# A change to a kernel

A Trainium2 kernel in raw Bass. Each change is traced through the code before it is run; then its result is given, and at the end why.

## The inputs

From the reference program:

~~~python
D_MODEL = 1024
BATCH = 1
SEQ = 512
DEPTH = 1
CHUNK = 64
N_META = 16
Q_BLOCK = 128
HEAD_DIM = 64
ROPE_DIM = HEAD_DIM // 4
ROPE_THETA = 500000.0
SB_HEADS = 8
DSA_HEADS = 8
KV_LATENT = 128
NOPE_DIM = HEAD_DIM - ROPE_DIM
IDX_HEADS = 8
IDX_DIM = 64
TOPK_MAX = 256
N_GROUPS = 4
EXP_PER_GROUP = 8
N_EXPERTS = N_GROUPS * EXP_PER_GROUP
TOP_E = 2
D_EXPERT = 512
EXPERT_BLOCK = 128
NORM_EPS = 1e-6
SB_W = SB_HEADS * HEAD_DIM
DSA_W = DSA_HEADS * HEAD_DIM
SPLITS = (SB_W, SB_W, SB_W, DSA_W, KV_LATENT, ROPE_DIM, IDX_HEADS * IDX_DIM, IDX_DIM, IDX_HEADS, D_MODEL, D_MODEL)
IN_WIDTH = 3 * SB_W + DSA_W + KV_LATENT + ROPE_DIM + IDX_HEADS * IDX_DIM + IDX_DIM + IDX_HEADS + 2 * D_MODEL
D_MIX = D_MODEL
CONV_CH = D_MIX // 2
CONV_GROUPS = 8
CONV_K = 3
N_HEADS = 8
N_KV_HEADS = 2
ATTN_WIDTH = N_HEADS * HEAD_DIM
KV_WIDTH = N_KV_HEADS * HEAD_DIM
IN_WIDTH_2 = 3 * CONV_CH + ATTN_WIDTH + 2 * KV_WIDTH
WINDOW = 128
BLOCK = 128
N_BUCKETS = 32
MAX_DISTANCE = 128
def setup_inputs(seed=0):
    out = dict(first_inputs(seed))
    for name, value in second_inputs(seed + 1).items():
        if name != "x":
            out[name + "_2"] = value
    return out
def setup_inputs(seed=0):
    import zlib
    import numpy as np
    out = dict(_drawn_inputs(seed))
    spreads = {}
    factors = {'b_group': 2.943,
     'b_router': 2.982,
     'q_norm_g_2': 4.786,
     'k_norm_g_2': 4.656,
     'sinks_2': 200.0}
    for name, (base, spread) in spreads.items():
        noise = np.random.default_rng([zlib.crc32(name.encode()), seed]).standard_normal(out[name].shape)
        drawn = base * np.exp(spread * noise) if base else spread * noise
        out[name] = jnp.asarray(drawn.astype(out[name].dtype))
    for name, factor in factors.items():
        out[name] = (out[name] * factor).astype(out[name].dtype)
    return out
~~~

## The kernel

This version passes the check below. Parts that the changes do not touch are left out, as marked.

~~~python
import numpy as np
import concourse.bass as bass
from concourse import mybir
from concourse.alu_op_type import AluOpType as ALU
from contextlib import ExitStack
from functools import partial
F32 = mybir.dt.float32
# ... lines 8 to 13 stand in the diff
META = 16
OUTSIDE = 4096
TK = T + META
EPS = 1e-6
class Steps:
    def __init__(self, sem, by):
        self.sem, self.by, self.n, self.at, self.total = sem, by, 0, {}, None
    def __call__(self, *name):
        self.n += self.by
        if name:
            if self.total is None:
# ... lines 25 to 29 left out
    def __getitem__(self, name):
        name = name if isinstance(name, tuple) else (name,)
        return self.sem, 1 if self.total is None else self.at[name]
    def now(self):
        return self.sem, self.n
    def end(self):
        return self.sem, 1 if self.total is None else self.total
# ... lines 37 to 39 left out
    def then_inc(self, sem, value):
        return self
# ... lines 42 to 46 left out
    def wait_ge(self, sem, value):
        if value > self.seen.get(id(sem), 0):
            self.seen[id(sem)] = value
            if not self.counting:
                self.eng.wait_ge(sem, value)
# ... lines 52 to 87 left out
ARENA = 53200
# ... lines 89 to 92 left out
O_WORK = 47360
# ... lines 94 to 102 left out
class Stage:
    def __init__(self, counter, name, engines):
        has = engines.split()
        self.pe = counter(name + "_pe") if "pe" in has else None
        self.ac = counter(name + "_act") if "ac" in has else None
        self.dv = counter(name + "_dve") if "dv" in has else None
        self.po = counter(name + "_pool") if "po" in has else None
    def all(self):
        return [x for x in (self.pe, self.ac, self.dv, self.po) if x is not None]
# ... lines 112 to 119 left out
def build(nc, A, ctx):
    with nc.sbuf_tensor("arena", [128, ARENA], F32) as AR:
        pass
    PS = ctx.enter_context(nc.psum_tensor("psum", [128, 8, 512], F32))
# ... lines 124 to 130 left out
    def alias(off, words):
        if (off, words) not in names:
            with ExitStack() as before:
                if off:
                    before.enter_context(nc.sbuf_tensor(f"before_{off}_{words}", [128, off], F32))
                with nc.sbuf_tensor(f"rounded_{off}_{words}", [128, words], F32R) as r:
                    names[off, words] = r
        return names[off, words]
    def parts(tensor, a):
        return tensor[:, :].rearrange("p (s a b) -> p s a b", s=2, a=a)
    def at(off, n):
# ... lines 142 to 147 stand in the diff
                eng.wait_ge(*made.end())
    XT = at3(O_XT, 8, TK)
    CST = at(O_CST, C_N)
    VEC = at(O_CST + C_N, V_N)
    SMALL = O_CST + C_N + V_N
    assert SMALL <= O_WORK
    IDENT = CST[:, C_ID:C_ID + 128]
# ... lines 155 to 158 left out
    IO = CST[:, C_IOTA:C_IOTA + 128]
# ... lines 160 to 165 left out
    OW = O_WORK
# ... lines 167 to 193 left out
    MT = at3(OW + 3 * TK, 8, META)
    COS = at(OW + TK, TK)
    SIN = at(OW + 2 * TK, TK)
    T1 = at(OW + 3 * TK, TK)
    T2 = at(OW + 4 * TK, TK)
# ... lines 199 to 210 left out
    def fetch(sp, slot, off, src, *name):
        sp.dma_start(out=at(off, src.shape[1] if len(src.shape) == 2 else 4096), in_=src).then_inc(*ring[slot](*name))
# ... lines 213 to 242 left out
    def norm1_ac(ac):
# ... lines 244 to 252 left out
        for k in range(8):
            ac.activation(u_part(k, 0), XT[:, k, :], ACT.Copy, scale=gain(k)).then_inc(*N1.ac("upper", k))
        ac.wait_ge(*d_in.end())
    def norm1_dv(dv):
# ... lines 257 to 262 left out
        for k in range(8):
            dv.wait_ge(*N1.ac["upper", k])
            dv.scalar_tensor_tensor(u_part(k, 1), XT[:, k, :], gain(k), u_part(k, 0).bitcast(F32), ALU.mult, ALU.subtract).then_inc(
                *N1.dv("lower", k))
        dv.wait_ge(*d_in.end())
    def mean_dv(dv):
# ... lines 269 to 273 left out
        dv.reciprocal(RN, RN).then_inc(*N1.dv("scale"))
        dv.wait_ge(*N1.dv["scale"])
# ... lines 276 to 286 left out
    WSP1 = [alias(o_kh, 2048), alias(o_kmb, 2048), alias(OW + 6 * TK, 2048)]
    SWAP = CST[:, C_SWAP:C_SWAP + 128]
    CHUNKS = 18
    UR = at3(OW + 6 * TK, 8, 128)
# ... lines 291 to 304 left out
    def proj_sp(sp):
        sp.wait_ge(*P.dv["split", 3])
        fetch(sp, 0, 0, A["wp1"][2], "wp1", 2)
        sp.wait_ge(*P.dv["split", 7])
        fetch(sp, 1, RING, A["wp1"][3], "wp1", 3)
        sp.wait_ge(*P.dv["split", 11])
# ... lines 311 to 314 left out
        sp.wait_ge(*P.dv["split", 15])
# ... lines 316 to 319 left out
        sp.wait_ge(*P.dv["split", 17])
# ... lines 321 to 337 left out
    def split_upper(ac, i):
        raw, there = proj_raw(i)
        ac.wait_ge(*there)
        if i >= 3:
            ac.wait_ge(*P.pe["chunk", i - 3])
        ac.activation(parts(WSP1[i % 3], 8)[:, 0], raw, ACT.Copy).then_inc(*P.ac("split", i))
    def split_lower(dv, i):
        raw, there = proj_raw(i)
        v = parts(WSP1[i % 3], 8)
        dv.wait_ge(*there)
        dv.wait_ge(*P.ac["split", i])
        dv.tensor_tensor(v[:, 1], raw, v[:, 0].bitcast(F32), ALU.subtract).then_inc(*P.dv("split", i))
    def proj_pe(pe):
        bank = [None] * 8
# ... lines 352 to 355 left out
        def project(j, b, hs, base):
            pe.wait_ge(*P.dv["split", j])
# ... lines 358 to 390 left out
        bank[6] = bank[7] = N1.dv["mean"]
# ... lines 392 to 404 left out
        bank[4] = bank[5] = P.dv["ckt"]
        project(17, 6, FULL, 0)
        bank[6] = bank[7] = P.dv["kk raw"]
# ... lines 408 to 414 left out
        bank[1] = P.dv["ckv", 0]
        pe.transpose(PS[0:16, 2, 0:128], CKT[:, 512:528], IDENT).then_inc(*P.pe("ckv", 1))
        bank[2] = P.dv["ckv", 1]
# ... lines 418 to 433 left out
        bank[0] = P.dv["wi"]
# ... lines 435 to 480 left out
    def proj_dv(dv):
# ... lines 482 to 487 left out
        def pair(x):
# ... lines 489 to 581 left out
    S = Stage(counter, "stick", "pe ac dv po")
# ... lines 583 to 639 left out
        bank = [None] * 8
# ... lines 641 to 690 left out
        ac.activation(e, e, ACT.Exp, scale=-1.0).then_inc(*S.ac())
        ac.wait_ge(*S.ac.now())
        ac.activation(e, e, ACT.Ln, bias=1.0).then_inc(*S.ac(*name))
# ... lines 694 to 763 left out
        po.affine_select(out=x, in_=x, pattern=[[1, 128]], compare_op=ALU.is_gt, fill=0.0,
                         base=0, channel_multiplier=-1).then_inc(*S.po(*name))
# ... lines 766 to 805 left out
        bank = [None] * 8
# ... lines 807 to 909 left out
        before = None
# ... lines 911 to 978 left out
        before = None
# ... lines 980 to 1046 left out
    def split_up(ac, i):
        raw, there, kk = up_raw(i)
# ... lines 1049 to 1052 left out
    def split_rest(dv, i):
        raw, there, kk = up_raw(i)
# ... lines 1055 to 1235 left out
    PLACES = [(5, O_TEMP + RING), (4, O_TEMP), (1, RING), (7, o_free), (0, 0), (2, 2 * RING), (3, 3 * RING), (6, o_w2x), (8, o_utok)]
# ... lines 1237 to 1240 left out
    def fetch_expert(sp, i):
        s, off = PLACES[i % 9]
# ... lines 1243 to 1294 left out
    def route_ac(ac):
# ... lines 1296 to 1300 left out
        for n in range(4):
            b = (4, 0, 6, 4)[n]
            ac.wait_ge(*R.pe["token", n])
            ac.activation(UTOK[:, n, :].rearrange("p (a b) -> p a b", a=2), PS[:, b:b + 2, :], ACT.Copy,
                          scale=RN4[:, n:n + 1]).then_inc(*R.ac("token", n))
# ... lines 1306 to 1323 left out
        def own():
            dv.wait_ge(*R.dv.now())
# ... lines 1326 to 1450 left out
        po.indirect_dma_start(out=XR[g % 2], out_offset=None, in_=xu,
                              in_offset=bass.IndirectOffsetOnAxis(ap=XI[:, g:g + 1].bitcast(U32), axis=0),
                              bounds_check=T - 1, oob_is_err=False).then_inc(*d_x[g % 2]("x", g))
    def store_y(po, s, x, inc):
        po.indirect_dma_start(out=yb, out_offset=bass.IndirectOffsetOnAxis(ap=YI[:, s:s + 1].bitcast(U32), axis=0),
                              in_=YS[x], in_offset=None, bounds_check=4 * T + 127, oob_is_err=False).then_inc(*inc)
# ... lines 1457 to 1755 left out
    X = XT[:, :, META:TK]
# ... lines 1757 to 1810 left out
        def own():
            dv.wait_ge(*FN.dv.now())
# ... lines 1813 to 1840 left out
        def own():
            dv.wait_ge(*FN.dv.now())
# ... lines 1843 to 1860 left out
        dv.tensor_tensor(W2[:, 12:16], W2[:, 4:8], W2[:, 8:12], ALU.mult).then_inc(*FN.dv("both"))
# ... lines 1862 to 1879 left out
        for p, last in ((1, 1), (2, 5), (3, 9)):
            sp.wait_ge(*F.dv["w", last])
            fetch(sp, p % 2, (p % 2) * RING, A["win2"][p], "win2", p)
        for p, last in ((0, 13), (1, 17)):
# ... lines 1884 to 1888 left out
    def splits_ac(ac):
        made = [0]
        def ahead(j):
            while made[0] < min(j, 26):
                i = made[0]
                made[0] += 1
                raw, there = mix_raw(i)
# ... lines 1896 to 1900 left out
    def splits_dv(dv):
        made = [0]
        def ahead(j):
            while made[0] < min(j, 26):
                i = made[0]
                made[0] += 1
                raw, there = mix_raw(i)
# ... lines 1908 to 1917 left out
    def mix_pe(pe):
        final_pe(pe)
        before = [None] * 8
# ... lines 1921 to 2006 left out
        def scales(r):
            if r:
                pe.wait_ge(*F.dv["normed", r - 1])
            pe.wait_ge(*F.dv["scale", r])
            for n in range(4):
                over_heads(pe, 1, n, RR[:, 2 * n:2 * n + 2])
            for j in range(4):
                ins = over_heads(pe, 2, j, RR[:, 8 + 2 * j:10 + 2 * j])
            ins.then_inc(*F.pe("scale", r))
        for i in range(12):
            project(6 + i, 4 + i % 2)
            before[4 + i % 2] = F.ac["uc", i // 3] if i % 3 == 0 else F.dv["uc" if i % 3 == 1 else "yc", i // 3]
            if i == 0:
                pe.wait_ge(*F.dv["k scale"])
# ... lines 2021 to 2038 left out
        def there(k):
# ... lines 2040 to 2046 left out
        before[3] = F.dv["score", 3]
# ... lines 2048 to 2055 left out
        before[0], before[1], before[2], before[6] = F.dv["mean", 3], F.dv["normed", 3], F.dv["normed", 3], F.ac["y square", 3]
        for i in range(8):
# ... lines 2058 to 2063 left out
            for k in ks:
                pe.wait_ge(*there(k))
# ... lines 2066 to 2074 left out
    def mix_ac(ac):
# ... lines 2076 to 2083 left out
        for j in range(4):
            ahead(5 + j)
            if j == 2:
                ac.wait_ge(*F.dv["k mean"])
                ac.activation(W1[:, 32:40], W1[:, 32:40], ACT.Sqrt, scale=64.0).then_inc(*F.ac("k root"))
# ... lines 2089 to 2120 left out
        def normed(r):
            ac.wait_ge(*F.dv["normed", r])
            for y in range(2):
                ac.activation(parts(YZ[y], 2)[:, 0, :, 128 * r:128 * r + 128], YT2[:, 2 * y:2 * y + 2, 128 * r:128 * r + 128],
                              ACT.Copy).then_inc(*F.ac("y split", r, y))
        def conv_split(i):
# ... lines 2127 to 2131 left out
            ac.activation(parts(HCR[i], 2)[:, 0], YC[:, 2 * i:2 * i + 2, :], ACT.Copy).then_inc(*F.ac("conv split", i))
        for i in range(12):
            ahead(9 + i)
            if i == 0:
                ac.wait_ge(*F.dv["q mean"])
                ac.activation(W1[:, 0:32], W1[:, 0:32], ACT.Sqrt, scale=64.0).then_inc(*F.ac("q root"))
# ... lines 2138 to 2169 left out
    def mix_dv(dv):
        ahead = splits_dv(dv)
        def own():
            dv.wait_ge(*F.dv.now())
# ... lines 2174 to 2186 left out
        dv.reciprocal(RQK[:, 32:40], W1[:, 32:40]).then_inc(*F.dv("k scale"))
        ahead(7)
        dv.memset(UC[:, :, 0:2], 0.0).then_inc(*F.dv("edge"))
        dv.wait_ge(*F.pe["k scale"])
        dv.scalar_tensor_tensor(K2, K2, GQK, PS[:, 2, :], ALU.mult, ALU.mult).then_inc(*F.dv("keys"))
        ahead(8)
        def score(n):
            kc0, nk = width(n)
            sc = S8[:, :, 128 * kc0:256]
            dv.wait_ge(*F.dv["q scale"])
# ... lines 2197 to 2221 left out
        def means(r):
# ... lines 2223 to 2227 left out
            dv.reciprocal(RR, RW).then_inc(*F.dv("scale", r))
        def normed(r):
            dv.wait_ge(*F.pe["scale", r])
# ... lines 2231 to 2236 left out
        def split(r):
            for y in range(2):
                v = parts(YZ[y], 2)[:, :, :, 128 * r:128 * r + 128]
                dv.wait_ge(*F.ac["y split", r, y])
                dv.tensor_tensor(v[:, 1], YT2[:, 2 * y:2 * y + 2, 128 * r:128 * r + 128], v[:, 0].bitcast(F32),
                                 ALU.subtract).then_inc(*(F.dv("y split", r) if y else F.dv()))
        def conv_split(i):
            v = parts(HCR[i], 2)
            dv.wait_ge(*F.ac["conv split", i])
            dv.tensor_tensor(v[:, 1], YC[:, 2 * i:2 * i + 2, :], v[:, 0].bitcast(F32), ALU.subtract).then_inc(
                *F.dv("conv split", i))
        dv.wait_ge(*d_bias.end())
        for i in range(12):
            j = i // 3
            ahead(9 + i)
            if i == 0:
# ... lines 2253 to 2255 left out
                dv.reciprocal(RQK[:, 0:32], W1[:, 0:32]).then_inc(*F.dv("q scale"))
# ... lines 2257 to 2275 left out
            if i in SCALES:
                split(SCALES[i])
# ... lines 2278 to 2285 left out
        split(2)
        means(3)
        normed(3)
        split(3)
# ... lines 2290 to 2300 left out
    H2 = at3(OW, 8, T)
# ... lines 2302 to 2304 left out
    DT, SMALL_T = 320, 64
    gd = nc.dram_tensor("gd", [128, 32, DT, 4], F32, kind="Internal").ap()
# ... lines 2307 to 2314 left out
    SV = at(o, 1024).rearrange("p (n h k) -> p n h k", n=4, h=16); o += 1024
    SI = at(o, 1024).rearrange("p (n h k) -> p n h k", n=4, h=16); o += 1024
    SF = at(o, 1024).rearrange("p (n h k) -> p n h k", n=4, h=16); o += 1024
    CU, CV = at3(o, 4, 64), at3(o + 256, 4, 64); o += 512
    O_EQ = o
# ... lines 2320 to 2337 stand in the diff
    IDXT = at(o, 64); o += 64
    PXS2 = at(o, SMALL_T); o += SMALL_T
    IDX2 = at(o, SMALL_T); o += SMALL_T
    assert o <= ARENA
# ... lines 2342 to 2350 stand in the diff
    WQH = [alias(O_TEMP, 1024), alias(O_EQ + 3072, 1024)]
    o = O_TEMP + 9216 + 5 * 1024
    FU = [o, 0, 2048, 2 * RING, 2 * RING + 2048, 3 * RING, 3 * RING + 2048, RING]
    assert o + 2048 <= 2 * O_TEMP
    FUH = [alias(x, 1024) for x in FU]
    FUL = [alias(x + 1024, 1024) for x in FU]
    FP = [at(RING + 2048 + DT * i, DT) for i in range(6)] + [at(DT * i, DT) for i in range(2)]
    es = nc.dram_tensor("es", [128, 8 * DT], F32, kind="Internal").ap()
# ... lines 2359 to 2381 left out
    def keys_sp(sp):
# ... lines 2383 to 2397 left out
        sp.dma_start(out=es[:, 0:6 * DT], in_=at(RING + 2048, 6 * DT)).then_inc(*d_es())
        sp.wait_ge(*Y.ac["out", 7])
        sp.dma_start(out=es[:, 6 * DT:8 * DT], in_=at(0, 2 * DT)).then_inc(*d_es())
    def keys_pe(pe):
# ... lines 2402 to 2412 left out
        pe.wait_ge(*N3.dv["scale"])
        over_rows(pe, 4, RR[:, 0:4]).then_inc(*N3.pe("scale"))
# ... lines 2415 to 2433 left out
        for u in range(8):
# ... lines 2435 to 2440 left out
            for k in range(8):
                hv = query_rows(k)[:, :, 0:DT]
                for i, (x, y) in enumerate(THREE):
                    ins = pe.matmul(PS[:, u % 3, 0:DT], w[x][:, k, :], hv[:, y, :], k == 0 and i == 0, k == 7 and i == 2)
# ... lines 2445 to 2447 left out
    def out_first(ac, u):
        ac.wait_ge(*Y.pe["product", u])
        ac.activation(FP[u], PS[:, u % 3, 0:DT], ACT.Copy).then_inc(*Y.ac("out", u))
    def keys_ac(ac):
# ... lines 2452 to 2467 left out
        for k in range(8):
            ac.wait_ge(*N3.dv["out", k])
            ac.activation(query_rows(k)[:, 0], H2[:, k, :], ACT.Identity, bias=MOD[:, 24 + k:25 + k]).then_inc(*Y.ac("rows", k))
            if k == 3:
                query_split(1)
        for k in range(8):
            ac.wait_ge(*K.dv["rows", k])
            ac.activation(H2[:, k, :], H2[:, k, :], ACT.Identity, bias=MOD[:, 24 + k:25 + k]).then_inc(*N3.ac("shift", k))
# ... lines 2476 to 2493 left out
    def pair_sums(eng, h, inc):
        va, vb = SV[:, :, 2 * h, :], SV[:, :, 2 * h + 1, :]
        eng.tensor_tensor(CU[:, :, 0:16], va[:, :, 0:1].to_broadcast([128, 4, 16]), vb, ALU.add).then_inc(*inc(False))
        for a0, a1, w, c in ((1, 4, 8, 16), (4, 8, 4, 40)):
            m = a1 - a0
            eng.tensor_tensor(CU[:, :, c:c + m * w].rearrange("p n (a b) -> p n a b", a=m),
                              va[:, :, a0:a1].unsqueeze(3).to_broadcast([128, 4, m, w]),
                              vb[:, :, 0:w].unsqueeze(2).to_broadcast([128, 4, m, w]), ALU.add).then_inc(*inc(False))
        eng.tensor_tensor(CU[:, :, 56:64], va[:, :, 8:16], vb[:, :, 0:1].to_broadcast([128, 4, 8]), ALU.add).then_inc(*inc(True))
    def keys_dv(dv):
        def own():
            dv.wait_ge(*K.dv.now())
        def sums(h):
            own()
            pair_sums(dv, h, lambda last: K.dv())
# ... lines 2509 to 2511 left out
        def top16(items, *name):
            own()
            for src, _, v, _ in items:
                dv.max(v[:, 0:8], src).then_inc(*K.dv())
            own()
            for src, _, v, x in items:
                dv.max_index(x[:, 0:8].bitcast(U32), v[:, 0:8], src).then_inc(*K.dv())
            for src, tmp, v, _ in items:
                dv.match_replace(tmp, v[:, 0:8], src, -3.0e38).then_inc(*K.dv())
# ... lines 2521 to 2524 left out
            for k, (_, tmp, v, x) in enumerate(items):
                dv.max_index(x[:, 8:16].bitcast(U32), v[:, 8:16], tmp).then_inc(
# ... lines 2527 to 2530 left out
        dv.reciprocal(RR[:, 0:4], RW[:, 0:4]).then_inc(*N3.dv("scale"))
        dv.wait_ge(*N3.pe["scale"])
# ... lines 2533 to 2535 left out
        for k in range(8):
            dv.wait_ge(*Y.ac["rows", k])
            dv.scalar_tensor_tensor(query_rows(k)[:, 1], H2[:, k, :], MOD[:, 24 + k:25 + k], query_rows(k)[:, 0].bitcast(F32),
                                    ALU.add, ALU.subtract).then_inc(*K.dv("rows", k))
# ... lines 2540 to 2551 left out
        dv.tensor_copy(SF, SI.bitcast(U32)).then_inc(*K.dv("index"))
        wait_all(dv, K)
    def keys_po(po):
        def query_rest(c):
            po.wait_ge(*Y.ac["wq", c])
            po.tensor_tensor(query_lower(c)[:, :], query_raw(c), WQH[c % 2][:, :].bitcast(F32), ALU.subtract).then_inc(
                *Y.po("wq", c))
        def first_rest(u):
            po.wait_ge(*Y.ac["upper", u])
            po.tensor_tensor(FUL[u][:, :], at(FU[u] + 1024, 1024), FUH[u][:, :].bitcast(F32), ALU.subtract).then_inc(
                *Y.po("lower", u))
        def sums(h):
            po.wait_ge(*K.dv["best", 2 * h + 1])
            pair_sums(po, h, lambda last: Y.po("sums", h) if last else Y.po())
# ... lines 2566 to 2578 left out
    G = Stage(counter, "gather", "pe ac dv po")
# ... lines 2580 to 2584 left out
    GG_W = 2 * DT + SMALL_T
    assert FB + 8 * DT <= FB + 3072 == 15360
# ... lines 2587 to 2589 left out
    H2R = at3(o, 8, DT)
    GSL = [o + 4 * DT * i for i in range(2)]; o += 8 * DT
# ... lines 2592 to 2597 left out
    HSR = [alias(o + 4 * DT * i, 4 * DT) for i in range(4)]; o += 16 * DT
# ... lines 2599 to 2602 left out
    assert o <= O_IT
    GGR = [alias(x, GG_W) for x in slots]
    o = OW
    GE = [at(o + DT * i, DT) for i in range(3)]; o += 3 * DT
    H2T = at(o, 1024); o += 1024
    H2T2 = at(o, 1024); o += 1024
    QUARTER_OF = [0, 0, 0, 1, 1, 2, 2, 3, 3, 0, 0, 0, 0, 0]
# ... lines 2610 to 2616 stand in the diff
    CHOICE = {1: 0, 2: 32}
    EARLY_SPLIT = QUADS - 4
    EXPS, PICK, TURN, ROWS_AT = 0, (9, 10, 11, 12), 20, 75
    def chosen_in(q4):
        n = max(n for n in CHOICE if CHOICE[n] <= q4)
        return n, q4 - CHOICE[n]
    def tile_of(q4):
        return min(q4 // 32, 2)
    def g_of(m):
        w = 4 * QUADS_OF[m]
# ... lines 2627 to 2648 stand in the diff
        turn(0)
        pe.wait_ge(*Y.ac["out", 7])
# ... lines 2651 to 2664 stand in the diff
                    turn(n)
    def gather_ac(ac):
        def exps(n):
            ac.wait_ge(*G.dv["px", n])
            ac.activation(PX, PX, ACT.Exp).then_inc(*G.ac("px", n))
# ... lines 2670 to 2696 stand in the diff
                    for q in range(4):
# ... lines 2698 to 2704 stand in the diff
                if step == EXPS:
                    exps(n)
                if q4 == ROWS_AT:
                    ac.wait_ge(*d_hl["h"])
                    ac.wait_ge(*G.dv["number", 2])
                    for y in range(4):
                        ac.activation(hs_parts(y)[:, 0], H2R[:, 2 * y:2 * y + 2, :], ACT.Copy).then_inc(*G.ac("h", y))
    def gather_dv(dv):
        io = PS[:, 6, 0:128]
        io16 = io[:, 0:16].unsqueeze(1).unsqueeze(1).to_broadcast([128, 4, 16, 16])
        def own():
            dv.wait_ge(*G.dv.now())
        def choice(n):
            if n == 2:
                own()
                dv.tensor_tensor(PXS.rearrange("p (h k) -> p h k", h=8), TV[:, 3], TV[:, 3, :, 0:1].to_broadcast([128, 8, 16]),
                                 ALU.subtract).then_inc(*G.dv("pxs"))
                dv.tensor_copy(SF3, SF[:, 3]).then_inc(*G.dv())
            ti = TI[:, n].bitcast(U32)
            eq = EQ if n else EQ_FIRST
            own()
            dv.tensor_tensor(PX, TV[:, n], TV[:, n, :, 0:1].to_broadcast([128, 8, 16]), ALU.subtract).then_inc(*G.dv("px", n))
            own()
            dv.tensor_scalar(PI[3].bitcast(U32), ti, 3, None, ALU.logical_shift_right).then_inc(*G.dv())
            dv.tensor_scalar(PI[1].bitcast(U32), ti, 2, None, ALU.logical_shift_right).then_inc(*G.dv())
            yield
            own()
            dv.tensor_copy(PI[0], PI[3].bitcast(U32)).then_inc(*G.dv())
            dv.tensor_copy(PI[1], PI[1].bitcast(U32)).then_inc(*G.dv())
            dv.tensor_copy(PI[2], ti).then_inc(*G.dv())
            yield
# ... lines 2736 to 2739 left out
            yield
# ... lines 2741 to 2745 left out
            yield
# ... lines 2747 to 2750 left out
            yield
# ... lines 2752 to 2754 left out
            dv.tensor_tensor(PI[1], PI[2], PI[1], ALU.subtract).then_inc(*G.dv())
            yield
            dv.wait_ge(*G.ac["px", n])
            own()
            dv.tensor_reduce(SMX, PX, AX, ALU.add).then_inc(*G.dv())
            own()
            dv.reciprocal(SMX, SMX).then_inc(*G.dv())
            yield
# ... lines 2763 to 2768 stand in the diff
                                 ALU.is_equal).then_inc(*G.dv("eq", n, s, h))
                yield
            if n:
                yield
                yield
            for s, h in PARTS:
                if n or s or h:
                    dv.wait_ge(*G.po["eq", n, s, h])
                else:
                    own()
                    dv.tensor_tensor(eq[s][:, h:h + 4], eq[s][:, h:h + 4], own_indices(n, s, h), ALU.mult).then_inc(*G.dv())
                own()
# ... lines 2781 to 2786 stand in the diff
                own()
                dv.tensor_copy(NUM2.bitcast(U32), NUMF).then_inc(*G.dv("idx", n))
                dv.tensor_copy(PX2, PX.rearrange("p h k -> p (h k)")).then_inc(*G.dv("px2"))
# ... lines 2790 to 2825 stand in the diff
                next(following, None)
                if q4 == ROWS_AT:
                    dv.wait_ge(*d_hl["h"])
                    for y in range(4):
                        hv = hs_parts(y)
                        dv.wait_ge(*G.ac["h", y])
                        dv.tensor_tensor(hv[:, 1], H2R[:, 2 * y:2 * y + 2, :], hv[:, 0].bitcast(F32), ALU.subtract).then_inc(
                            *G.dv("h", y))
    def gather_po(po):
        def pick(n, s, h):
# ... lines 2836 to 2859 stand in the diff
    E = Stage(counter, "dense", "pe ac dv")
    d_out = dma_counter("out")
    d_rows = [dma_counter(f"rows{i}") for i in range(len(ROWS_OF))]
    AHEAD = 3
    UNITS = dense_units()
    LOOP, TAIL = UNITS[:-3], (125, 126, 127)
    assert tuple(UNITS[-3:]) == tuple(("v", x) for x in TAIL)
    FEW, REST, ROUNDS = SMALL_T, 128, 32
# ... lines 2868 to 2891 left out
    def g_piece(sp, p):
        sp.dma_start(out=at(GSL[p % 2], 4 * DT), in_=gd[:, p].rearrange("p t r -> p (t r)")).then_inc(*ring[3 + p % 2]("g", p))
    def g_slice(x):
        return at(GSL[(x // 4) % 2], 4 * DT).rearrange("p (t r) -> p t r", r=4)[:, :, x % 4]
    TURNED_ROWS = [at(O_TEMP + 2048 + 1024 * i, 1024) for i in range(3)]
    def dense_sp(sp):
        def write(m, q, t0=0, n=None):
            n = 4 * QUADS_OF[m] if n is None else n
            a0 = 2 if m == 2 and q == 0 else 8 * q
            last = t0 + n == 4 * QUADS_OF[m]
            sp.dma_start(out=gd[:, a0:8 * q + 8, 128 * m + t0:128 * m + t0 + n, :], in_=g_of(m)[:, a0:8 * q + 8, t0:t0 + n, :]).then_inc(
                *(d_gd[m % 2][q]("g", m) if last else d_gd[m % 2][q]()))
# ... lines 2904 to 2908 left out
        sp.dma_start(out=H2R, in_=hs[:, :, 0:DT]).then_inc(*d_hl("h"))
# ... lines 2910 to 2926 left out
        sp.dma_start(out=at(FB, 8 * DT), in_=es).then_inc(*d_first())
# ... lines 2928 to 2933 left out
        sp.dma_start(out=H2S, in_=hs[:, :, DT:512]).then_inc(*d_hrest("rest"))
        def piece(c):
            sp.wait_ge(*E.dv["split", 2 * (c - 3) + 1])
            if c >= 8 and c % 4 == 0 and c < 124 - 3:
# ... lines 2938 to 2940 left out
                if p > 3:
                    sp.wait_ge(*E.dv["weighted", 4 * p - 5])
# ... lines 2943 to 2961 left out
        sp.dma_start(out=out[:, :, DT:T], in_=X[:, :, DT:T]).then_inc(*d_out())
        for n in (0, 2, 1):
            t0, t1 = 128 * n, min(128 * n + 128, DT)
            for h in range(2):
                sp.wait_ge(*E.dv["x", n, 4 * h + 3])
                sp.dma_start(out=out[:, 4 * h:4 * h + 4, t0:t1], in_=X[:, 4 * h:4 * h + 4, t0:t1]).then_inc(*d_out())
        sp.wait_ge(*d_out.end())
    def gated(x):
        return at(FB + DT * x, DT) if x < 8 else GE[x % 3]
    def gg_of(x):
        return GGR[x % 4][:, 0:2 * DT].rearrange("p (s t) -> p s t", s=2)
    def dense_po(po):
# ... lines 2974 to 2976 left out
        for i, (kind, k, c) in enumerate(ROWS_IN_TURN):
            if i < len(ROWS_OF) and QUARTER_OF[i]:
                po.wait_ge(*d_gd[0][QUARTER_OF[i]]["g", 2])
            if i == 9:
                po.wait_ge(*d_gd[0][0]["g", 2])
                po.wait_ge(*E.dv["weighted", 7])
# ... lines 2983 to 2989 left out
            if kind == "dot":
                src, column = A["u_rows"], IDX[:, k:k + 1]
            elif kind == "few dot":
                src, column = A["u_rows"], IDX2[:, k:k + 1]
            elif kind == "sum":
                src, column = A["v_rows"], IDX[:, k:k + 1]
            else:
                src, column = A["v_rows"], IDXT[:, 32 * c + k:32 * c + k + 1]
            po.indirect_dma_start(out=ROWS_OF[i % len(ROWS_OF)], out_offset=None, in_=src,
                                  in_offset=bass.IndirectOffsetOnAxis(ap=column.bitcast(U32), axis=0)).then_inc(
                *d_rows[i % len(ROWS_OF)]("row", i))
    def dense_pe(pe):
# ... lines 3002 to 3011 left out
        def rows_of_hidden(name):
# ... lines 3013 to 3017 left out
            for k in range(8):
                src = H2T2[:, 128 * k:128 * k + 128] if name == "few" else H2S[:, k, FEW:FEW + 128]
                ins = pe.transpose(PS[:, 6 + k // 4, 128 * (k % 4):128 * (k % 4) + 128], src, IDENT)
            ins.then_inc(*E.pe("few rows" if name == "few" else "rows"))
        def few_weights():
            pe.wait_ge(*E.dv["w", "few"])
            for c in range(2):
                p = 64 * c
                ins = pe.matmul(PS[p:p + 64, 6, 0:64], Z2[p:p + 64, :], IDENT[p:p + 64, p:p + 64], True, True)
            ins.then_inc(*E.pe("wt"))
        def fold_few():
            pe.wait_ge(*E.ac["few sum"])
            for k in range(4):
                ins = pe.transpose(PS[:, 6, 128 * k:128 * k + 128], H2T2[:, 128 * k:128 * k + 128], IDENT)
            ins.then_inc(*E.pe("fold", "few"))
        def fold_rest():
# ... lines 3034 to 3036 left out
            for k in range(8):
                ins = pe.transpose(PS[:, 6 + k // 4, 128 * (k % 4):128 * (k % 4) + 128], H2T[:, 128 * k:128 * k + 128], IDENT)
            ins.then_inc(*E.pe("fold", "rest"))
        def sums_of(j, x, n):
# ... lines 3041 to 3049 left out
            for half in range(2):
                ins = pe.matmul(PS[0:64, 4 + half, :], gg[:, 0, 256:DT], v[:, 1, 512 * half:512 * half + 512], False, x == 127)
            return ins
        def turn(n):
# ... lines 3054 to 3062 left out
        pe.wait_ge(*G.ac["g", QUADS - 2])
        pe.wait_ge(*G.dv["h", 3])
        for j, (kind, x) in enumerate(LOOP):
            pe.wait_ge(*E.dv["split", j])
# ... lines 3067 to 3090 left out
        for n in (0, 2, 1):
            for x in TAIL:
                pe.wait_ge(*E.dv["split", unit("v", x)])
# ... lines 3094 to 3100 left out
    def split_act(ac, j):
# ... lines 3102 to 3106 left out
        if j == 4:
            ac.wait_ge(*E.dv["weighted", 3])
        ac.wait_ge(*ring[(j // 2) % 3]["raw", j // 2])
        ac.activation(SPL[j % 5][:, 0:1024], at(RAW[(j // 2) % 3] + 1024 * (j % 2), 1024), ACT.Copy).then_inc(*E.ac("split", j))
    def dense_ac(ac):
        def split(j):
            split_act(ac, j)
        def product(x):
            ac.activation(at(FB + DT * x, DT), at(FB + DT * x, DT), ACT.Gelu_apprx_tanh).then_inc(*E.ac("gelu", x))
        def upper(x, e):
            ac.wait_ge(*E.dv["weighted", x])
# ... lines 3118 to 3120 left out
            ac.activation(GGR[x % 4][:, 2 * DT:GG_W], e[:, 256:DT], ACT.Copy).then_inc(*E.ac("gg", x))
# ... lines 3122 to 3134 left out
        for j, (kind, x) in enumerate(UNITS):
# ... lines 3136 to 3143 left out
            if kind == "u":
# ... lines 3145 to 3148 left out
                ac.activation(e, PS[:, 7, 0:DT], ACT.Gelu_apprx_tanh).then_inc(*E.ac("gelu", x))
# ... lines 3150 to 3163 left out
    def dense_dv(dv):
        def split(j):
            s = SPL[j % 5]
            dv.wait_ge(*E.ac["split", j])
            if j == 4:
                dv.wait_ge(*E.dv["weighted", 7])
            dv.tensor_tensor(s[:, 1024:2048], at(RAW[(j // 2) % 3] + 1024 * (j % 2), 1024), s[:, 0:1024].bitcast(F32),
                             ALU.subtract).then_inc(*E.dv("split", j))
        def weigh(x):
# ... lines 3173 to 3175 left out
            dv.tensor_tensor(gated(x), gated(x), g_slice(x), ALU.mult).then_inc(*E.dv("weighted", x))
        def product(x):
            e, p = at(FB + DT * x, DT), x // 4
            dv.wait_ge(*E.ac["gelu", x])
            dv.tensor_tensor(e[:, 256:DT], e[:, 256:DT], g_of(2)[:, p, :, x % 4], ALU.mult).then_inc(*E.dv())
            dv.wait_ge(*ring[3 + p]["g", p])
            dv.tensor_tensor(e[:, 0:256], e[:, 0:256], at3(G_FIRST[p], 256, 4)[:, :, x % 4], ALU.mult).then_inc(*E.dv("weighted", x))
        def lower(x, e):
            gg = gg_of(x)
            dv.wait_ge(*E.ac["gg", x])
            dv.tensor_tensor(gg[:, 1, :], e, gg[:, 0, :].bitcast(F32), ALU.subtract).then_inc(*E.dv("gg", x))
        def choice():
            def own():
                dv.wait_ge(*E.dv.now())
# ... lines 3190 to 3259 left out
        for j, (kind, x) in enumerate(UNITS):
# ... lines 3261 to 3274 left out
            for k in FEW_DOTS.get(j, []):
                row, there = rows_of("few dot", k, 0)
# ... lines 3277 to 3279 left out
            for k in DOTS.get(j, []):
                row, there = rows_of("dot", k, 0)
# ... lines 3282 to 3284 left out
            for k in SUMS.get(j, []):
                row, there = rows_of("sum", k, 0)
# ... lines 3287 to 3303 left out
                dv.tensor_tensor(BOTH, IDENT[:, 0:64], IDENT[:, 64:128], ALU.add).then_inc(*E.dv("both"))
# ... lines 3305 to 3312 left out
            if j in FOLD:
# ... lines 3314 to 3316 left out
                for k in range(8):
                    c = 128 * (k % 4)
                    src = PS[:, 6, c + 64 * (k // 4):c + 64 * (k // 4) + 64] if few else PS[:, 6 + k // 4, c:c + 128]
# ... lines 3320 to 3325 left out
        def folded(n):
            dv.wait_ge(*E.pe["turned", n])
            for k in range(8):
                if n == 2:
                    src, dst = PS[:, 4, 64 * k:64 * k + 64], X[:, k, 256:DT]
                else:
                    src, dst = PS[:, 2 * n + k // 4, 128 * (k % 4):128 * (k % 4) + 128], X[:, k, 128 * n:128 * n + 128]
# ... lines 3333 to 3468 left out
~~~

## The check

Each version is built for the chip and then run in the instruction-level simulator with its race detector on. The run must end, and the outputs must be finite and agree with the reference within bounds. A version can fail by a data race, a semaphore race, a deadlock, NaN or inf, wrong values, a read of memory that it has not written, or a refusal by the build. The simulator fills memory that was never written with NaN and refuses most reads of bytes that still belong to an earlier tile. The race detector takes semaphore waits and drains, with what follows from them, as order. Queue order serves between TensorE's matmuls and transposes, except in the row-tile case below; on another engine it does not order a compute instruction's write after an earlier compute instruction's read, whatever the distance. It also counts as data races, when nothing orders them, two engines on one PSUM bank and 32-partition quadrant, reads included; two matmuls from different row tiles of one tiling mode into one bank and quadrant; and two Pool instructions in which different Q7 cores both read or both write the same 16 partitions, the cores being counted from each operand's start partition. A wait on an engine's compute instruction covers its earlier compute instructions. Most reads of SBUF or PSUM bytes last written under another tensor's name are refused, padding included.

## Change 1, to the kernel above

~~~diff
--- before.py
+++ after.py
@@ -8,6 +8,7 @@
 F32R = mybir.dt.float32r
 U32 = mybir.dt.uint32
 I32 = mybir.dt.int32
+F16 = mybir.dt.float16
 ACT = mybir.ActivationFunctionType
 AX = mybir.AxisListType.X
 T = 512
@@ -142,6 +143,8 @@
         return AR[:, off:off + n]
     def at3(off, a, b):
         return AR[:, off:off + a * b].rearrange("p (a b) -> p a b", a=a)
+    def short(off, n):
+        return AR[:, off:off + n // 2].bitcast(F16)
     def wait_all(eng, *stages):
         for stage in stages:
             for made in stage.all():
@@ -2320,18 +2323,19 @@
     EQ = [at(o + 2048 * i, 2048).rearrange("p (h k i) -> p h k i", h=8, k=16) for i in range(2)]; o += 4096
     EQ_FIRST = [q.rearrange("p a b -> p (a b)").rearrange("p (h k i) -> p h k i", h=8, k=16) for q in QP]
     O_IT = o
-    IT = [at(o + 512 * i, 512) for i in range(3)]; o += 1536
+    o += 1536
     TV, TI = (at(o + 512 * i, 512).rearrange("p (n h k) -> p n h k", n=4, h=8) for i in range(2)); o += 1024
     PX = at3(o, 8, 16); o += 128
     PI = [at3(o + 128 * i, 8, 16) for i in range(4)]; o += 512
-    NA, NW = at(o, 512), at(o + 512, 512); o += 1024
+    O_NA = o; o += 1024
+    O_IAB = o
     IAB = [at(o + 128 * i, 128) for i in range(2)]; o += 256
     SF3 = TI[:, 0:2].rearrange("p n h k -> p (n h k)").rearrange("p (h k) -> p h k", h=16)
     EQ3 = [x.rearrange("p (h k i) -> p h k i", h=4, k=16) for x in (at(O_IT, 1024), at(O_IT + 1536 + 1024 + 128 + 512, 1024))]
     NUM3 = PI[2].rearrange("p h k -> p (h k)")
     SMX = at(o, 8); o += 8
     assert o <= O_CST, o
-    NB = 4
+    NB = 3
     o = 52624
     PXS = at(o, 128); o += 128
     IDX = at(o, 128); o += 128
@@ -2342,9 +2346,16 @@
     NUM2 = at(OW + 4096, 128)
     NUMF = at(OW + 4352, 128)
     PX2 = at(OW + 4224, 128)
-    AH = [at3(OW + 512 * i, 4, 128) for i in range(NB)]
-    BH = [at3(OW + 512 * (NB + i), 4, 128) for i in range(NB)]
-    BH2 = [at3(OW + 512 * (NB + 2 * i), 8, 128) for i in range(NB // 2)]
+    EQS = [short(x, 2048).rearrange("p (a s t) -> p a s t", s=2, t=8) for x in (OW, OW + 2048, O_IT)]
+    UPW, LOW = ([short(x + 512 * y, 1024).rearrange("p (a t) -> p a t", t=8) for x, y in places]
+                for places in (((OW + 1024, 0), (OW + 3072, 0), (O_IT + 1024, 0)), ((OW + 1024, 1), (OW + 3072, 1), (O_NA, 0))))
+    IO8 = short(O_NA + 512, 1024).rearrange("p (a t) -> p a t", t=8)
+    IAB16 = [short(OW + 4864 + 64 * i, 128) for i in range(2)]
+    WHL = [short(OW + 4992 + 64 * i, 128) for i in range(2)]
+    WSC = at(OW + 4480, 160).rearrange("p (s o x) -> p s o x", s=2, x=2)
+    LOWS = short(OW + 4640, DT)
+    ID16 = short(OW + 4800, 128)
+    ONE16 = 32768.0
     WQ = (0, 2, 3, 1)
     Y = Stage(counter, "first products", "pe ac po")
     FH = [alias(O_TEMP + 9216 + 1024 * k, 1024) for k in range(5)] + [alias(O_EQ + 1024 * k, 1024) for k in range(3)]
@@ -2610,7 +2621,7 @@
     ROWS_OF = [at(x, 1024) for x in [o, o + 1024] + rows]
     H2S = at3(o, 8, 512 - DT)
     assert o + 2048 <= 52624
-    LEAD = 3
+    LEAD = 2
     QUADS_OF = (32, 32, 16)
     FIRST = (0, 32, 64, 80)
     QUADS = 80
@@ -2627,22 +2638,29 @@
         return AR[:, OG[m % 2]:OG[m % 2] + 128 * w].rearrange("p (a t r) -> p a t r", a=32, r=4)
     def hs_parts(y):
         return HSR[y][:, :].rearrange("p (s k t) -> p s k t", s=2, k=2)
-    def by_vector(q4):
-        return 2 if q4 % 4 == 2 or q4 % 8 == 0 else 1
-    def by_scalar(q4):
-        return 2 if q4 % 8 == 5 else 1
+    OCTS = QUADS // 2
+    def low_by_scalar(o8):
+        return 2 if o8 % 2 else 0
+    def turned16(n):
+        there = PS[:, 6, 256:512] if n == 1 else PS[:, 7, 0:256]
+        return there.bitcast(F16).rearrange("p (s t) -> p s t", s=4)
+    def of_oct(o8):
+        m = tile_of(2 * o8)
+        t0 = 8 * o8 - 128 * m
+        return m, turned16(m)[:, :, t0:t0 + 8]
     PARTS = ((0, 0), (0, 4), (1, 0), (1, 4))
     def own_indices(n, s, h):
         v = (SF[:, n] if n < 3 else SF3).rearrange("p (h s) k -> p h s k", s=2)
         return v[:, h:h + 4, s, :].unsqueeze(2).to_broadcast([128, 4, 16, 16])
     def gather_pe(pe):
         def turn(n):
-            pe.wait_ge(*(G.dv["pair", n, 1, 4] if n < 2 else G.dv["number", n]))
+            pe.wait_ge(*(G.dv["codes", n] if n < 2 else G.dv["number", n]))
+            pe.wait_ge(*G.dv["split", n])
+            pe.wait_ge(*G.ac["identity"])
             if n:
                 pe.wait_ge(*G.dv["it", n - 1])
-            for s in range(3):
-                src = IAB[s] if s < 2 else PX.rearrange("p h k -> p (h k)")
-                ins = pe.transpose(PS[:, 7, 128 * s:128 * s + 128], src, IDENT)
+            for s in range(4):
+                ins = pe.transpose(turned16(n)[:, s, :], (IAB16 + WHL)[s], ID16)
             if n == 2:
                 ins = pe.transpose(PS[:, 7, 384:512], NUMF, IDENT)
             ins.then_inc(*G.pe("turn", n))
@@ -2651,14 +2669,17 @@
         for m in range(3):
             for x4 in range(QUADS_OF[m]):
                 q4 = FIRST[m] + x4
-                i, b = q4 % NB, q4 % 6
-                pe.wait_ge(*G.dv["hot", q4])
-                pe.wait_ge(*G.po["hot", q4])
-                pe.wait_ge(*G.ac["hot", q4])
+                o8, b = q4 // 2, q4 % 6
+                i = o8 % NB
+                pe.wait_ge(*G.dv["hot", o8])
+                pe.wait_ge(*G.po["hot", o8])
+                pe.wait_ge(*G.ac["hot", o8])
                 if q4 > 5:
                     pe.wait_ge(*G.ac["g", q4 - 6])
                 for x in range(4):
-                    ins = pe.matmul(PS[:, b, 128 * x:128 * x + 128], BH[i][:, x, :], AH[i][:, x, :], True, True)
+                    t = 4 * (q4 % 2) + x
+                    for part in (UPW, LOW):
+                        ins = pe.matmul(PS[:, b, 128 * x:128 * x + 128], EQS[i][:, :, 1, t], part[i][:, :, t], part is UPW, part is LOW)
                 ins.then_inc(*G.pe("g", q4))
                 n, step = chosen_in(q4)
                 if step == TURN:
@@ -2670,27 +2691,28 @@
             if n == 2:
                 ac.wait_ge(*G.dv["pxs"])
                 ac.activation(PXS, PXS, ACT.Exp).then_inc(*G.ac("pxs"))
-        def one_hots(q4):
-            i, t0, m = q4 % NB, 4 * q4, tile_of(q4)
-            ac.wait_ge(*G.dv["it", m])
-            if q4 >= NB:
-                ac.wait_ge(*G.pe["g", q4 - NB])
-            for x in range(4 - by_scalar(q4), 4):
-                t = t0 + x
-                ac.activation(AH[i][:, x, :], IO, ACT.Abs, bias=NA[:, t:t + 1]).then_inc(*G.ac())
-                ac.wait_ge(*G.ac.now())
-                ac.activation(AH[i][:, x, :], AH[i][:, x, :], ACT.Relu, scale=NW[:, t:t + 1], bias=IT[2][:, t:t + 1]).then_inc(
-                    *(G.ac("hot", q4) if x == 3 else G.ac()))
+        def weighted(o8):
+            i = o8 % NB
+            ac.wait_ge(*G.dv["eq8", o8])
+            low = low_by_scalar(o8)
+            for x in range(2):
+                ac.activation(UPW[i][:, :, 6 + x], EQS[i][:, :, 0, 6 + x], ACT.Copy, scale=WSC[:, 0, o8, x:x + 1]).then_inc(
+                    *(G.ac("hot", o8) if x and not low else G.ac()))
+            for x in range(low):
+                ac.activation(LOW[i][:, :, 6 + x], EQS[i][:, :, 0, 6 + x], ACT.Copy, scale=WSC[:, 1, o8, x:x + 1]).then_inc(
+                    *(G.ac("hot", o8) if x else G.ac()))
+        ac.activation(IO8, IO.unsqueeze(2).to_broadcast([128, 128, 8]), ACT.Copy).then_inc(*G.ac())
+        ac.activation(ID16, IDENT, ACT.Copy).then_inc(*G.ac("identity"))
         exps(0)
         for u in range(4, 8):
             out_first(ac, u)
-        for q4 in range(LEAD):
-            one_hots(q4)
+        for o8 in range(LEAD):
+            weighted(o8)
         for m in range(3):
             for x4 in range(QUADS_OF[m]):
                 q4 = FIRST[m] + x4
-                if q4 + LEAD < QUADS:
-                    one_hots(q4 + LEAD)
+                if q4 % 2 == 0 and q4 // 2 + LEAD < OCTS:
+                    weighted(q4 // 2 + LEAD)
                 if x4 == 0 and m == 1:
                     ac.wait_ge(*d_es.end())
                 if x4 == 0 and m > 1:
@@ -2698,7 +2720,7 @@
                         ac.wait_ge(*d_gd[m % 2][q]["g", m - 2])
                 ac.wait_ge(*G.pe["g", q4])
                 ac.activation(g_of(m)[:, :, 4 * x4:4 * x4 + 4, :], PS[:, q4 % 6, :].rearrange("p (x a r) -> p a x r", x=4, r=4),
-                              ACT.Copy).then_inc(*G.ac("g", q4))
+                              ACT.Copy, scale=1.0 / ONE16).then_inc(*G.ac("g", q4))
                 if q4 == EARLY_SPLIT:
                     split_act(ac, 0)
                 n, step = chosen_in(q4)
@@ -2763,6 +2785,12 @@
             own()
             dv.tensor_tensor(PX, PX, SMX.unsqueeze(2).to_broadcast([128, 8, 16]), ALU.mult).then_inc(*G.dv())
             yield
+            flat = PX.rearrange("p h k -> p (h k)")
+            own()
+            dv.tensor_scalar(WHL[0], flat, ONE16, None, ALU.mult).then_inc(*G.dv())
+            own()
+            dv.scalar_tensor_tensor(WHL[1], flat, ONE16, WHL[0], ALU.mult, ALU.subtract).then_inc(*G.dv("split", n))
+            yield
             for s, h in PARTS:
                 own()
                 dv.tensor_tensor(eq[s][:, h:h + 4], io16, PI[s][:, h:h + 4].unsqueeze(3).to_broadcast([128, 4, 16, 16]),
@@ -2781,6 +2809,8 @@
                 dv.tensor_reduce(IAB[s].rearrange("p (h k) -> p h k", h=8)[:, h:h + 4], eq[s][:, h:h + 4], AX, ALU.add).then_inc(
                     *G.dv("pair", n, s, h))
                 yield
+            own()
+            dv.tensor_copy(short(OW + 4864, 256), at(O_IAB, 256)).then_inc(*G.dv("codes", n))
             if n == 2:
                 own()
                 dv.scalar_tensor_tensor(NUMF, IAB[0], 128.0, IAB[1], ALU.mult, ALU.add).then_inc(*G.dv("number", n))
@@ -2790,36 +2820,41 @@
             yield
             dv.wait_ge(*G.pe["turn", n])
             t0, w = 128 * n, 4 * QUADS_OF[n]
-            for s in range(3):
-                dv.tensor_copy(IT[s][:, t0:t0 + w], PS[:, 7, 128 * s:128 * s + w]).then_inc(*G.dv())
             if n == 2:
                 dv.tensor_copy(IDXT.bitcast(U32), PS[:, 7, 448:512]).then_inc(*G.dv())
-            own()
-            dv.tensor_scalar(NA[:, t0:t0 + w], PS[:, 7, 0:w], -1.0, None, ALU.mult).then_inc(*G.dv())
-            dv.tensor_scalar(NW[:, t0:t0 + w], PS[:, 7, 256:256 + w], -1.0, None, ALU.mult).then_inc(*G.dv("it", n))
+            o0 = t0 // 8
+            dv.tensor_copy(WSC[:, :, o0:o0 + w // 8, :], turned16(n)[:, 2:4, 0:w].rearrange("p s (o x) -> p s o x", x=8)[:, :, :, 6:8]).then_inc(
+                *G.dv())
+            dv.tensor_copy(LOWS[:, t0:t0 + w], turned16(n)[:, 3, 0:w]).then_inc(*G.dv("it", n))
             yield
-        def one_hots(q4):
-            i, t0, m = q4 % NB, 4 * q4, tile_of(q4)
+        def equal(o8):
+            i, (m, there) = o8 % NB, of_oct(o8)
             dv.wait_ge(*G.dv["it", m])
-            if q4 % 2 == 0:
-                if q4 >= NB:
-                    dv.wait_ge(*G.pe["g", q4 + 1 - NB])
-                dv.tensor_tensor(BH2[i // 2], io.unsqueeze(1).to_broadcast([128, 8, 128]),
-                                 IT[1][:, t0:t0 + 8].unsqueeze(2).to_broadcast([128, 8, 128]), ALU.is_equal).then_inc(*G.dv())
-            for x in range(by_vector(q4)):
-                dv.tensor_scalar(AH[i][:, x, :], io, IT[0][:, t0 + x:t0 + x + 1], IT[2][:, t0 + x:t0 + x + 1],
-                                 ALU.is_equal, ALU.mult).then_inc(*(G.dv("hot", q4) if x == by_vector(q4) - 1 else G.dv()))
+            if o8 >= NB:
+                dv.wait_ge(*G.pe["g", 2 * (o8 - NB) + 1])
+            dv.tensor_tensor(EQS[i], IO8.unsqueeze(2).to_broadcast([128, 128, 2, 8]),
+                             there[:, 0:2, :].unsqueeze(1).to_broadcast([128, 128, 2, 8]), ALU.is_equal).then_inc(*G.dv("eq8", o8))
+        def weighted(o8):
+            i, (m, there) = o8 % NB, of_oct(o8)
+            dv.wait_ge(*G.dv["eq8", o8])
+            dv.tensor_tensor(UPW[i][:, :, 0:6], EQS[i][:, :, 0, 0:6], there[:, 2, 0:6].unsqueeze(1).to_broadcast([128, 128, 6]),
+                             ALU.mult).then_inc(*G.dv("hot", o8))
         dv.wait_ge(*K.ac["s", 14])
         dv.tensor_copy(io, IO).then_inc(*G.dv())
         for _ in choice(0):
             pass
-        for q4 in range(LEAD):
-            one_hots(q4)
+        dv.wait_ge(*G.ac["identity"])
+        equal(0)
+        equal(1)
+        weighted(0)
         for m in range(3):
             for x4 in range(QUADS_OF[m]):
                 q4 = FIRST[m] + x4
-                if q4 + LEAD < QUADS:
-                    one_hots(q4 + LEAD)
+                o8 = q4 // 2 + LEAD
+                if q4 % 2 == 0 and o8 < OCTS:
+                    equal(o8)
+                if q4 % 2 == 0 and o8 <= OCTS:
+                    weighted(o8 - 1)
                 n, step = chosen_in(q4)
                 if step == 0:
                     following = choice(n)
@@ -2836,24 +2871,20 @@
             po.wait_ge(*G.dv["eq", n, s, h])
             eq = EQ if n else EQ_FIRST
             po.tensor_tensor(eq[s][:, h:h + 4], eq[s][:, h:h + 4], own_indices(n, s, h), ALU.mult).then_inc(*G.po("eq", n, s, h))
-        def one_hots(q4):
-            i, t0, m = q4 % NB, 4 * q4, tile_of(q4)
-            po.wait_ge(*G.dv["it", m])
-            if q4 >= NB:
-                po.wait_ge(*G.pe["g", q4 - NB])
-            last = 3 - by_scalar(q4)
-            for x in range(by_vector(q4), last + 1):
-                po.tensor_scalar(AH[i][:, x, :], IO, IT[0][:, t0 + x:t0 + x + 1], IT[2][:, t0 + x:t0 + x + 1],
-                                 ALU.is_equal, ALU.mult).then_inc(*(G.po("hot", q4) if x == last else G.po()))
+        def weighted(o8):
+            i, w = o8 % NB, 8 - low_by_scalar(o8)
+            po.wait_ge(*G.dv["eq8", o8])
+            po.tensor_tensor(LOW[i][:, :, 0:w], EQS[i][:, :, 0, 0:w], LOWS[:, 8 * o8:8 * o8 + w].unsqueeze(1).to_broadcast([128, 128, w]),
+                             ALU.mult).then_inc(*G.po("hot", o8))
         for s, h in PARTS[1:]:
             pick(0, s, h)
-        for q4 in range(LEAD):
-            one_hots(q4)
+        for o8 in range(LEAD):
+            weighted(o8)
         for m in range(3):
             for x4 in range(QUADS_OF[m]):
                 q4 = FIRST[m] + x4
-                if q4 + LEAD < QUADS:
-                    one_hots(q4 + LEAD)
+                if q4 % 2 == 0 and q4 // 2 + LEAD < OCTS:
+                    weighted(q4 // 2 + LEAD)
                 n, step = chosen_in(q4)
                 if step in PICK:
                     pick(n, *PARTS[PICK.index(step)])
~~~

### Trace

1. The hunks, in order.
 - `F16` and `short(off, n)` are added: an arena view of n halves in n//2 words.
 - `IT`, `NA`, `NW`, `AH`, `BH`, `BH2` go. `EQS`, `UPW`, `LOW` (three slots, `NB = 3`), `IO8`, `IAB16`, `WHL`, `WSC`, `LOWS`, `ID16` come.
 - `LEAD` becomes 2 and counts groups of eight tokens.
 - `turn(n)` does four fp16 transposes, into bank 7 for n=0,2 and bank 6 for n=1.
 - PE does two fp16 matmuls per token. ACT, DVE and Pool each get a `weighted`; DVE gets `equal`. The ACT evacuation scales by 1/32768.
 - `choice` gains a split step with one yield, and a `codes` copy.

2. Space. From OW: `EQS[0]` 0–1024, `UPW[0]` 1024–1536, `LOW[0]` 1536–2048, `EQS[1]` 2048–3072, `UPW[1]` 3072–3584, `LOW[1]` 3584–4096, `NUM2` 4096–4224, `PX2` –4352, `NUMF` –4480, `WSC` 4480–4640, `LOWS` –4800, `ID16` –4864, `IAB16` –4992, `WHL` –5120. 47360+5120 = 52480, below `PXS` at 52624. At `O_IT`: `EQS[2]` takes 1024 words and `UPW[2]` 512, ending where `TV` starts. `O_NA` holds `LOW[2]` and then `IO8`, 512 words each. No two new buffers overlap.

3. Does the later stage touch these places too early? `GE`, `H2T` and `H2T2` take OW..OW+3008, so `ROWS_OF[0]` is OW+3008..4032, row 1 is OW+4032..5056 and `H2S` is OW+3008..4544. The old `BH[3]`, at 3584–4096 and read by `g` 79, already lay under both rows and `H2S`. The waits that start those loads are in left-out lines. A wait that covers `g` 79 also covers every reader of `WSC` and `LOWS`, since `g` 79 follows the three `hot` 39. `EQ3` reuses `O_IT` and `O_NA` in the dense choice, where PE now reads `EQS[2]` until `g` 77. ACT's second split is issued after it has waited for `g` 79; the exact DVE lines are not printed.

4. Operands. `equal` writes [128,128,2,8], three free dims; in0 is `IO8` with strides 8,0,1, in1 is a PSUM broadcast with strides 0,128,1. Only one input is PSUM, and the Trainium skill on PSUM allows DVE fp16 reads at element alignment. Pool's inputs are `EQS` and `LOWS`, both SBUF. ACT scales with F32 `[128,1]` columns of `WSC`. All start at partition 0.

5. The fp16 transposes write `turned16`, the same dtype. The Trainium skill on PSUM says 2-byte transposes write pairs as one word; here each run is 128 long, unit step, starting on a word, so every element lands at its own address. They clear bits, not data, so `io` at bank 6 words 0–128 keeps its values beside words 256–512. Bank 7 has `turned16` in words 0–256 and `NUMF` in 384–512, also disjoint.

6. Could DVE read a bank while PE turns into it? `turn(1)` writes bank 6 after `codes` 1; DVE's last `io` read for n=1 is before that on its own semaphore, and between `codes` 1 and the `turn` wait DVE only runs `equal`/`weighted` of tile 0, in bank 7. `turn(2)` writes bank 7 after `number` 2; choice 2 starts at q4=32, when octs up to 18 are compared and 0–15 are long past, and those DVE reads precede `number`. Octs 16–31 read bank 6. `choice(2)` reads `io` in bank 6 after `it` 1, which waited for `turn` 1. PE's matmuls use banks 0–5. The suspicion closes.

7. Slots, first trips. DVE: `equal(0)`, `equal(1)`, `weighted(0)`; q4=0: `equal(2)`, `weighted(1)`; q4=2: `equal(3)` into slot 0 waits `g` 1, which needs `hot` 0 of all three engines, already issued. Middle, q4=20: `equal(12)` waits `g` 19, which needs oct 9; `weighted(11)` follows. Last: q4=74 `equal(39)`, q4=76 `o8 = 40`, so only `weighted(39)`. ACT and Pool write `UPW` and `LOW` after `eq8`, and thus after the PE reads that `equal` waited for. No cycle and no unordered reuse appear.

8. The generator against the fixed steps. Segments 0–7 end with the PX product, 8 is the new split, and 9–12 are the four `eq`. `PICK` is 9–12, so Pool's first pick waits for an `eq` of the same q4, issued by DVE after work that needs only `g` 7 or earlier. Segments 13 and 14 are empty, 15–18 reduce, 19 makes `codes`, 20 waits for `turn`. PE turns at the end of q4=20 and needs `hot` 10, issued long before. Tile 1 is needed by `equal(16)` at q4=28, tile 2 by `equal(32)` at q4=60; choice 2 has its turn at q4=52. It fits.

9. First writers. `IO8` and `ID16` are ACT's first two instructions; DVE waits `identity` before `equal(0)`, and each `turn` waits it. `IAB16` comes from one copy of 256 words after `own()`. `WHL[1]` follows `WHL[0]` after `own()`, and `turn` waits `split`. `WSC` and `LOWS` are written before `it`, `equal` waits `it`, and ACT and Pool wait `eq8`. `WHL` is rewritten only after the previous `turn` wait. Every name comes through `AR`. Earlier readers of the `O_NA` and OW+4800 bytes are not shown.

10. Coverage. Even octs: Pool writes `LOW` 0–7, DVE `UPW` 0–5, ACT `UPW` 6–7. Odd octs: Pool 0–5, ACT `LOW` 6–7. `hot` is named on ACT's last instruction in both cases. `WSC` is 2·40·2 = 160, filled 16, 16 and 8 octs. All columns have a writer.

11. Values. Codes stay under 128, exact in fp16. Weights are at most 1, so w·32768 fits; upper plus remainder holds about 22 bits. PE accumulates the two parts in fp32, with `first_mm` on `UPW` only, and the four groups of a bank run one after another on disjoint columns. Stationary is the second code, moving the weighted first one, as before; the scale undoes 32768. Wrong values are not expected.

12. Forecast: a pass. The riskiest new access is DVE's long-lived reading of the turned values in banks 6 and 7 beside PE's next turn; `pe.wait_ge(*(G.dv["codes", n] if n < 2 else G.dv["number", n]))` closes it. What remains open is the left-out users of `O_IT`, `O_NA` and OW+4480..5120, a possible race only.

Verdict before the run: it passes the check (chance of passing: 77 in 100).

### Result

The version passed the check. It also gave the right result on a Trainium2 chip.

## Why change 1 passed

A near version failed with a data race:

~~~text
PsumBankConflict: PSUM bank conflict (core 0): Activation READ(psum) and the earlier DVE READ(psum) both use PSUM bank 7, partitions 0-31, and nothing orders them: the earlier instruction is DVE instruction #1509 and engine Activation is only synchronized with DVE instructions through #1508.
Prior Instruction I-19492 : DVE TensorCopy wait:S[gather_pe]>=1 out=[dt.float16@arena_set+104000:[[106400, 128], [1, 128]]] in=[dt.float16@psum_set+7552:[[8192, 128], [1, 128]]]  update:S[gather_dve]++1
[cut]
~~~

From that version to this one:

~~~diff
--- before.py
+++ after.py
@@ -2643,5 +2643,6 @@
         return 2 if o8 % 2 else 0
     def turned16(n):
-        return PS[:, 7, 256 * (n % 2):256 * (n % 2) + 256].bitcast(F16).rearrange("p (s t) -> p s t", s=4)
+        there = PS[:, 6, 256:512] if n == 1 else PS[:, 7, 0:256]
+        return there.bitcast(F16).rearrange("p (s t) -> p s t", s=4)
     def of_oct(o8):
         m = tile_of(2 * o8)
@@ -2659,9 +2660,8 @@
             if n:
                 pe.wait_ge(*G.dv["it", n - 1])
-                pe.wait_ge(*G.ac["it", n - 1])
             for s in range(4):
                 ins = pe.transpose(turned16(n)[:, s, :], (IAB16 + WHL)[s], ID16)
             if n == 2:
-                ins = pe.transpose(PS[:, 6, 128:256], NUMF, IDENT)
+                ins = pe.transpose(PS[:, 7, 384:512], NUMF, IDENT)
             ins.then_inc(*G.pe("turn", n))
         turn(0)
@@ -2692,15 +2692,7 @@
                 ac.wait_ge(*G.dv["pxs"])
                 ac.activation(PXS, PXS, ACT.Exp).then_inc(*G.ac("pxs"))
-        def scales(n):
-            o0, w = 16 * n, QUADS_OF[n] // 2
-            ac.wait_ge(*G.pe["turn", n])
-            ac.activation(WSC[:, :, o0:o0 + w, :], turned16(n)[:, 2:4, 0:8 * w].rearrange("p s (o x) -> p s o x", x=8)[:, :, :, 6:8],
-                          ACT.Copy).then_inc(*G.ac("it", n))
         def weighted(o8):
             i = o8 % NB
-            if o8 % 16 == 0:
-                scales(o8 // 16)
             ac.wait_ge(*G.dv["eq8", o8])
-            ac.wait_ge(*G.ac["it", o8 // 16])
             low = low_by_scalar(o8)
             for x in range(2):
@@ -2830,5 +2822,8 @@
             t0, w = 128 * n, 4 * QUADS_OF[n]
             if n == 2:
-                dv.tensor_copy(IDXT.bitcast(U32), PS[:, 6, 192:256]).then_inc(*G.dv())
+                dv.tensor_copy(IDXT.bitcast(U32), PS[:, 7, 448:512]).then_inc(*G.dv())
+            o0 = t0 // 8
+            dv.tensor_copy(WSC[:, :, o0:o0 + w // 8, :], turned16(n)[:, 2:4, 0:w].rearrange("p s (o x) -> p s o x", x=8)[:, :, :, 6:8]).then_inc(
+                *G.dv())
             dv.tensor_copy(LOWS[:, t0:t0 + w], turned16(n)[:, 3, 0:w]).then_inc(*G.dv("it", n))
             yield
~~~

The easiest place to break is the turned PSUM data, in bank 7 for tiles 0 and 2 and bank 6 for tile 1. In this version only DVE reads it: `dv.tensor_copy(WSC[:, :, o0:o0 + w // 8, :], turned16(n)[:, 2:4, 0:w]...` moves ACT's scales to SBUF, `LOWS` serves Pool, and `equal` waits `it` before `eq8` releases both.

In the near version ACT's `scales` read `turned16(n)[:, 2:4, ...]` after only `ac.wait_ge(*G.pe["turn", n])`, while DVE copied `LOWS` from the same bank. The message's source, 7552 halves, is 7·1024 + 3·128: bank 7, row 3 of tile 0, the `LOWS` copy. That copy is DVE instruction #1509 and ACT was synchronized only through #1508. Two engines reading one bank and quadrant is a conflict, by the message and by the Trainium skill's PSUM page, which measured the ScalarE and VectorE read pair.

PE's next turn is safe too. For n=1, `there = PS[:, 6, 256:512] if n == 1 else PS[:, 7, 0:256]` puts it in bank 6 while `equal` reads bank 7, and `codes` follows the last `io` read. For n=2 DVE is reading bank 6.

The trace in hindsight. The forecast was right. Step 6 settled PE's turns: the bank split, plus the waits on `codes` and `number`, keep PE's turns off the banks that DVE reads. Steps 4 and 9 put ACT's scales in SBUF and order them, but never ask whether ACT and DVE might read one bank together, the fault of the near version. Step 12 credits the quoted wait (`codes`, or `number` for n=2) alone, though step 6 also needs the bank split for n=1 and n=2. Step 3 rested on left-out waits and on DVE lines that are not printed; the pass settles its doubts for the checker, as it does the open users of `O_IT` and `O_NA` in step 12.

To carry over. When data turned into PSUM is left there for longer use, list every engine that reads or writes that bank and quadrant, reads against reads included, and check that a wait orders each pair of accesses by two different engines.
